# A change to a kernel

A Trainium2 kernel in raw Bass. Each change is traced through the code before it is run; then its result is given, and at the end why.

## The inputs

From the reference program:

~~~python
D_MODEL = 1024
BATCH = 1
SEQ = 256
DEPTH = 1
DEC_BATCH = 8
DEC_SEQ = 4
PAST_LEN = 2048
PAGE_SIZE = 128
RW_HEADS = 8
RW_HEAD_DIM = 64
RW_WIDTH = RW_HEADS * RW_HEAD_DIM
DECAY_LORA = 64
ICLR_LORA = 64
GATE_LORA = 128
RW_PROJ = 3 * RW_WIDTH + DECAY_LORA + ICLR_LORA + GATE_LORA
GN_EPS = 64e-5
CONV_WIDTH = D_MODEL - RW_WIDTH
CONV_GROUPS = 8
CONV_K = 31
LN_EPS = 1e-5
MIX_WIDTH = RW_WIDTH + CONV_WIDTH
IN_PROJ = RW_PROJ + 2 * CONV_WIDTH
N_MEM = 256
X_HEADS = 4
X_HEAD_DIM = D_MODEL // X_HEADS
ATTN_SCALE = X_HEAD_DIM ** -0.5
N_EXPERTS = 32
TOP_K = 4
D_EXPERT = D_MODEL
SWIGLU_LIMIT = 7.0
SWIGLU_ALPHA = 1.702
NORM_EPS = 1e-5
kernel_name = "hybrid_rwkv7_conformer_memxattn_moe_step"
~~~

The reference program's inputs, by name, type and shape:

~~~text
x_prompt: float32 [1, 256, 1024]
x_sample: float32 [8, 4, 1024]
mem_prompt: float32 [1, 256, 1024]
state_shift: float32 [1, 8, 1792]
state_wkv: float32 [1, 8, 8, 64, 64]
state_conv: float32 [1, 8, 30, 512]
cache_mem_k: float32 [1, 8, 256, 4, 256]
cache_mem_v: float32 [1, 8, 256, 4, 256]
g_mix: float32 [1, 1024]
w_in: float32 [1, 1024, 2816]
mu_shift: float32 [1, 1792]
w0: float32 [1, 512]
w_decay_up: float32 [1, 64, 512]
a0: float32 [1, 512]
w_iclr_up: float32 [1, 64, 512]
w_glora_up: float32 [1, 128, 512]
k_k: float32 [1, 512]
k_a: float32 [1, 512]
r_k: float32 [1, 8, 64]
gn_g: float32 [1, 512]
gn_b: float32 [1, 512]
dw_w: float32 [1, 31, 512]
dw_b: float32 [1, 512]
cln_g: float32 [1, 512]
cln_b: float32 [1, 512]
w_out: float32 [1, 1024, 1024]
g_xattn: float32 [1, 1024]
g_mem: float32 [1, 1024]
w_q: float32 [1, 1024, 1024]
w_mk: float32 [1, 1024, 1024]
w_mv: float32 [1, 1024, 1024]
w_o: float32 [1, 1024, 1024]
g_moe: float32 [1, 1024]
w_router: float32 [1, 1024, 32]
b_router: float32 [1, 32]
w_moe_gate: float32 [1, 32, 1024, 1024]
b_moe_gate: float32 [1, 32, 1024]
w_moe_up: float32 [1, 32, 1024, 1024]
b_moe_up: float32 [1, 32, 1024]
w_moe_down: float32 [1, 32, 1024, 1024]
b_moe_down: float32 [1, 32, 1024]
g_final: float32 [1024]
~~~

## The kernel

This version passes the check below. Parts that the changes do not touch are left out, as marked.

~~~python
from contextlib import ExitStack
import concourse.bass as bass
from concourse import mybir
F32 = mybir.dt.float32
I32 = mybir.dt.int32
ALU = mybir.AluOpType
ACT = mybir.ActivationFunctionType
AX = mybir.AxisListType
P = 128
D = 1024
KT = D // P
SEQ = 256
NB, NT = 8, 4
TOK = SEQ + NB * NT
TT = 3
TAIL = TOK - 2 * 128
NE, TOPK = 32, 4
CAP = 64
ROUNDS = -(-TOK // CAP)
PAIRS = NE // 2
PARTS = 5
# ... lines 22 to 26 left out
BIASED = 6
# ... lines 28 to 57 left out
    at = [f[:2] for f in FRONT].index((name, part))
# ... lines 59 to 75 left out
def used_up_to(load):
    return OPENED + sum(frees(l % 12 // 2, l % 2) for l in range(load + 1))
# ... lines 78 to 84 left out
def stored(l, w, c, last=False):
# ... lines 86 to 91 left out
def build(nc, A, O):
    with ExitStack() as ctx:
# ... lines 94 to 97 left out
        def part(base, at, *dims):
            n = 1
            for d in dims:
                n *= d
            a = base[:, at:at + n]
            names = "abcd"[:len(dims)]
            if len(dims) == 1:
                return a
            return a.rearrange(f"p ({' '.join(names)}) -> p {' '.join(names)}", **dict(zip(names, dims)))
        SLOT = 4 * D
# ... lines 108 to 110 left out
        arena = sb("arena", [P, 27096])
        xT = sb("xT", [P, KT, TT * P])
# ... lines 113 to 130 left out
        ident, ones, mean64, istack = C("ident"), C("ones"), C("mean64"), C("istack")
# ... lines 132 to 142 left out
        memV = part(arena, 6400, 2, D)
# ... lines 144 to 160 left out
        probs = part(arena, 13056, 8, MEM)
        probsT = part(arena, 15104, 2, 2, 4 * P)
        osam = part(arena, 17152, MEM)
        ssam = arena[:, 17408:17664]
        rs_mem = arena[:, 16536:16792]
# ... lines 166 to 172 stand in the diff
        b_gate = arena[0:NE, 13056:14080]
        b_up = arena[NE:2 * NE, 13056:14080]
        b_down = arena[2 * NE:3 * NE, 13056:14080]
        gf_tail = ring[:, 4 * SLOT + D:4 * SLOT + D + 256]
        h_tail = arena[0:2 * TAIL, 14080:14592]
        h_tok = part(arena, 14592, 2, D)
        hexT = (part(arena, 16640, 4, 2, CAP), part(arena, 17152, 4, 2, CAP))
        gT = part(arena, 17664, 2, TOK)
        x_tail = part(arena, 17664, KT, TAIL)
        logit_parts = arena[:, 16640:16640 + TOK]
        combT = arena[2 * NE:3 * NE, 18240:18528]
        one_e = part(arena, 12928, 2, CAP)[0:2 * NE]
        pick = part(arena, 10752, TT, 2, CAP)
        wpick = part(arena, 11136, TT, 2, 2, CAP)
        ye = (arena[:, 11904:12416], arena[:, 12416:12928])
        after_x = xT[:, :, :].rearrange("p k t -> p (k t)")
        xe = part(after_x, 0, KT, 2, CAP)
        gmin, sig, ug, hid = (after_x[:, at:at + 512] for at in (1024, 1536, 2048, 2560))
        y_out = (after_x[:, 2048:3072], after_x[:, 0:1024])
        w_r = part(arena, 18528, KT, NE)
        b_r = const[:, 640:672]
        logit = part(const, 672, TT, NE + TOPK)
        top8 = part(const, 780, TT, 8)
        others = part(const, 804, TT, NE + TOPK)
# ... lines 197 to 199 left out
        mask = part(const, 912, TT, NE)
        comb = part(const, 1008, TT, NE + 2)
        pos = part(const, 1110, TT, NE + 2)
# ... lines 203 to 207 left out
        load = const[:, 1221:1222]
        sq_half = const[:, 1222:1226]
# ... lines 210 to 212 left out
        before, iota = C("before"), C("iota")
        before32, first32, lane32 = C("before32"), C("first32"), C("lane32")
# ... lines 215 to 247 left out
        def p_alone(m, b, h):
            return arena[:, (m * XH + h) * 288 + b * 32:(m * XH + h) * 288 + b * 32 + 32]
        def QB(n):
            return QBp[:, n, :, :] if n < NC - 1 else bt[:, :, 0:P]
        ps = ctx.enter_context(nc.psum_tensor("ps", [P, 8, 512], F32))
# ... lines 253 to 259 stand in the diff
            mk_ps mk_out mv_ps mv_out prep mix_b v_ps v_out cm_ps cm_out tok_ps tok_out filled x0t x0_ps x0_out
            m0_ready m_ready z_ps z_out xz_ps x_add ws_ps ws_out u_ps u_out ys_ps y_out st_ps s0_out
            sf_ps wf smp_ps smp_out um_ready sd_ps snew yc cc cnorm csig mix_done
            conv wout_ps xres q_ps q_out s_ps s_max s_exp s_norm pt_ps pt_out o_ps o_out
            sk_ps ss_max ss_exp ss_norm st2_ps st2_out sv_ps so_out so_ps oT_out wo_ps xres2 osent conv_sent state_sent dve_c
            xt_done ssq_done logit_ps max_done exp_done mask_done pos_ps route_set htok_ready
            route_ready
            used pick_ready disp_done xe_ready one_ready gate_done g_ready sig_ready up_done wpickT_done gT_ready hid_ready hT_done hT_ready
            ye_ready scat_done y_added comb_ready combT_ps combT_ready tail_ps piece0 piece1 piece2 out_ready out_sent round_pos dve_m""".split()
        S = {n: sem(n) for n in NAMES}
# ... lines 270 to 272 left out
        def counted(eng):
            n = {}
            def tell(name, ins, wait=True):
                ins.then_inc(S[name], 1)
# ... lines 277 to 280 left out
        class Chain:
            def __init__(self, eng, s, base=0):
                self.eng, self.s, self.base, self.n = eng, s, base, 0
            def __call__(self, ins):
                ins.then_inc(self.s, 1)
# ... lines 286 to 288 left out
        def _(sp):
            sp.dma_start(xT[:, 0:4, 0:TOK], A["xT"][:, 0:4, :]).then_inc(S["x_in"], 16)
            sp.dma_start(vec[:, :], A["vec"]).then_inc(S["piece2"], 16)
            sp.dma_start(ring[:, 0:D], A["w_in"][0][:, 0:D]).then_inc(S["piece0"], 16)
            sp.dma_start(xT[:, 4:, 0:TOK], A["xT"][:, 4:, :]).then_inc(S["x_in2"], 16)
            sp.dma_start(ring[:, D:2 * D], A["w_in"][0][:, D:2 * D]).then_inc(S["piece1"], 16)
            sp.dma_start(ring[:, 2 * D:SLOT], A["w_in"][0][:, 2 * D:]).then_inc(slot_in[0], 16)
# ... lines 296 to 342 left out
            def final_rows(r):
                sp.wait_ge(S["used"], r * (USED * PAIRS) + used_up_to(load_of(PAIRS - 1, 1, 0)))
                sp.dma_start(gf_row, A["g_final_row"].broadcast_to([P, D])).then_inc(S["ext_ld"], 16)
                for d in range(4):
                    sp.dma_start(gf_tail[TAIL * d:TAIL * (d + 1)], A["g_final_row"][:, 256 * d:256 * (d + 1)].broadcast_to([TAIL, 256])).then_inc(S["ext_ld"], 16)
            def wait_used(r, load):
                q, n, c = load // 12, load % 12 // 2, load % 2
                if frees(n, c):
                    sp.wait_ge(S["used"], r * (USED * PAIRS) + used_up_to(load))
                else:
                    sp.wait_ge(S["up_done" if n in (1, 3) else "down_done"], r * (2 * PAIRS) + (2 * q + 1 + (n in (3, 5))))
            def experts(r, q):
                opening, last = isinstance(r, int) and q == 0, q == PAIRS - 1
                for n, (w, p) in enumerate(MATRICES):
                    e = 2 * q + p
                    if q in WHOLE:
                        load = load_of(q, n, 1)
                        i = slot_of(load)
                        wait_used(r, load - SLOTS)
                        sp.dma_start(whole_slot(i), w[e, :, :]).then_inc(slot_in[i], 16)
                        continue
                    for c in range(2):
                        load = load_of(q, n, c)
# ... lines 366 to 371 left out
                        elif not (opening and n == 5):
                            wait_used(r, load - SLOTS)
                        if opening and i == RING:
                            small()
                        if last and n == 5:
                            for k in range(4):
                                sp.dma_start(weights(i)[:, k * D:(k + 1) * D], src[:, k * D:(k + 1) * D]).then_inc(S[LAST_ROWS[c][k]] if k < 3 else slot_in[i], 16)
                        elif opening and n == 5:
                            for k in range(4):
                                sp.wait_ge(S["used"], 4 * c + k + 1)
                                sp.dma_start(weights(i)[:, k * D:(k + 1) * D], src[:, k * D:(k + 1) * D]).then_inc(S["x_in"] if k < 3 else slot_in[i], 16)
# ... lines 383 to 386 left out
            def results(r):
                for n, (dst, src) in enumerate(RESULTS):
                    sp.wait_ge(S["out_ready"], r * PARTS + n + 1)
# ... lines 390 to 393 left out
            sp.wait_ge(S["route_ready"], 2)
            n = sp.value_load(load_i[0:1, 0:1], min_val=0, max_val=TOK)
            results(0)
            with sp.If(n > CAP):
                with sp.Fori(1, ROUNDS) as r:
                    with sp.If(n > r * CAP):
# ... lines 400 to 403 left out
                        sp.wait_ge(S["out_sent"], r * (16 * PARTS) + 16 * PARTS)
                        sp.sem_inc(S["router_in"], 1)
            sp.wait_ge(S["out_sent"], 16 * PARTS)
# ... lines 407 to 409 left out
        def rounds(eng, step, closing, next_round=None):
# ... lines 411 to 413 left out
            eng.wait_ge(S["route_ready"], 2)
# ... lines 415 to 478 left out
        def _(pe):
# ... lines 480 to 484 left out
            def mm(out, lhsT, rhs, start=True, stop=True):
                return nc.tensor.matmul(out, lhsT, rhs, start=start, stop=stop)
# ... lines 487 to 547 left out
            def mem_piece(i):
                if i < 16:
                    m, first, steps = i // 2, 4 * (i % 2), 4
# ... lines 551 to 554 left out
                else:
                    m, first, steps = (i - 16) // 4, 2 * (i % 4), 2
# ... lines 557 to 637 left out
            def X(o, l, n, w, c):
# ... lines 639 to 643 left out
            for l, _ in enumerate(LEVELS):
# ... lines 645 to 665 left out
                for n in range(ns):
# ... lines 667 to 671 left out
                    for at in range(len(straight)):
                        for bank, (w, c) in ((b, straight[at]), (b + 1, crossed[at])):
                            for h in range(2):
                                o = half(h, side(l, c))
                                x, y_ = X(o, l, n, 1, c), Z(o, l, n, c)
# ... lines 677 to 764 left out
            def group_mean(late):
                pe.wait_ge(S["y_out"], 4 if late else 3)
# ... lines 767 to 812 left out
            for n in range(NC - 1):
# ... lines 814 to 829 left out
                if n:
                    pe.wait_ge(S["y_out"], n)
# ... lines 832 to 861 left out
            def x_squares():
                take(7)
                pe.wait_ge(S["h_done"], 3 * KT + 2)
                mm(ps[:, 7, 0:TOK], ones, xsq[:, 0, :]).then_inc(S["sum_ps"], 1)
# ... lines 866 to 888 left out
            for half_ in range(2):
                pe.wait_ge(S["s_norm"], 4 * half_ + 4)
                for m in range(2):
                    for h in range(2):
                        for t in range(2):
                            last = nc.tensor.transpose(ps[:, 2 * half_ + m, (2 * h + t) * P:(2 * h + t + 1) * P],
                                                       probs[:, 4 * half_ + 2 * h + t, m * P:(m + 1) * P], ident)
# ... lines 896 to 904 left out
            for m in range(2):
                last = nc.tensor.transpose(ps[:, 5, m * P:(m + 1) * P], ssam[:, m * P:(m + 1) * P], ident)
# ... lines 907 to 910 left out
            for n in range(4):
                i, f = front_fill("cache_v", n)
                vals = part(ring, i * SLOT, 2, 2, D)
# ... lines 914 to 921 left out
            for d in range(2):
                last = nc.tensor.transpose(ps[:, 7, d * P:(d + 1) * P], osam[:, d * P:(d + 1) * P], ident)
# ... lines 924 to 929 left out
            def route(ks, fresh):
                for i, k in enumerate(ks):
                    pe.wait_ge(S["xres2"], k + 1)
                    nc.tensor.matmul(psD[NE * i:NE * (i + 1), 0:TOK], w_r[:, k, :], xT[:, k, 0:TOK], start=fresh, stop=False, skip_group_check=True)
            def route_last(k):
                pe.wait_ge(S["xres2"], k + 1)
                for i in range(4):
                    ts = slice(i * TOK // 4, (i + 1) * TOK // 4)
                    last = nc.tensor.matmul(psD[NE * i:NE * (i + 1), ts], w_r[:, k, :], xT[:, k, ts], start=False, stop=True, skip_group_check=True)
                last.then_inc(S["sum_ps"], 1)
            def logits():
                pe.wait_ge(S["sq_done"], 9 + KT)
                for j in range(2):
                    nc.tensor.matmul(psT[:, j * NE:(j + 1) * NE], logit_parts[:, j * P:(j + 1) * P], lane32, start=False, stop=True, skip_group_check=True)
                for d in range(2):
                    last = nc.tensor.matmul(psT[TAIL * d:TAIL * (d + 1), 2 * NE:3 * NE], logit_parts[:, SEQ:TOK], lane32,
                                            start=False, stop=True, skip_group_check=True)
                return last
            def square_sums(src, first, last):
                for j in range(2):
                    nc.tensor.matmul(psT[:, TT * NE + j:TT * NE + j + 1], src[:, j * P:(j + 1) * P], ones[:, 0:1],
                                     start=(first and j == 0), stop=last, skip_group_check=True)
                for d in range(4):
                    nc.tensor.matmul(psT[TAIL * d:TAIL * (d + 1), TT * NE + 2:TT * NE + 3], src[:, SEQ:TOK], ones[:, 0:1],
                                     start=False, stop=last, skip_group_check=True)
# ... lines 955 to 959 left out
            square_sums(sqsum, True, False)
            route_last(KT - 1)
            pe.wait_ge(S["xsq"], KT)
            square_sums(sqx[:, KT - 1, :], False, True)
# ... lines 964 to 970 stand in the diff
                    last = mm(psU[TAIL * d:TAIL * (d + 1), k * P:(k + 1) * P], xT[:, 4 * d + k, SEQ:TOK], ident)
            last.then_inc(S["xt_done"], 1)
            pe.wait_ge(S["mask_done"], 2)
            pe.wait_ge(S["route_set"], 2)
            ranks = psG[:, 0:TT * NE].rearrange("p (j e) -> p j e", e=NE)
            nc.tensor.matmul(ranks[:, 0:2, :], before, mask[:, 0:2, :], start=True, stop=False, skip_group_check=True)
            nc.tensor.matmul(ranks[:, 1:3, :], ones, mask[:, 0, :].unsqueeze(1).broadcast_to([P, 2, NE]), start=False, stop=False, skip_group_check=True)
            nc.tensor.matmul(ranks[:, 2, :], ones, mask[:, 1, :], start=False, stop=False, skip_group_check=True)
            nc.tensor.matmul(ranks[:, 2, :], before32, mask[:, 2, :], start=False, stop=True, skip_group_check=True).then_inc(S["pos_ps"], 1)
            AT = (slice(0, CAP), slice(CAP, P))
            def product(out, lhs, r, q, n, ks, fresh, done=None, swap=False):
                opening, pieces, whole = isinstance(r, int) and q == 0, q == PAIRS - 1 and n == 5, q in WHOLE
                for k in ks:
                    load = load_of(q, n, k // 4)
                    i = slot_of(load)
                    if pieces and k % 4 < 3:
                        pe.wait_ge(S[LAST_ROWS[k // 4][k % 4]], r * 16 + (48 if k == 2 else 32))
                    elif whole and k == 0 or not whole and k % 4 == 0 or pieces and k % 4 == 3:
                        come = slot_of(asked(load))
                        pe.wait_ge(slot_in[come], r * (16 * PER_ROUND[come]) + 16 * (FRONT_FILLS[come] + landings(asked(load))))
                    if opening and n == 0 and k == 4:
                        pe.wait_ge(S["xe_ready"], 2)
                    if opening and n == 5 and k == 0:
                        pe.wait_ge(S["x_in"], 16 + 6 * 16)
                    for h in range(2):
                        last = nc.tensor.matmul(out[AT[h ^ swap], :], lhs(k), part(weights(i), 0, 4, D)[:, k % 4, h * 512:(h + 1) * 512],
                                                start=(fresh and k == 0), stop=(k == KT - 1), skip_group_check=True)
# ... lines 998 to 1001 left out
            def biases(p):
                for out, b, o in ((psG, b_gate, slice(0, NE)), (psU, b_up, slice(NE, 2 * NE))):
                    for h in range(2):
                        last = nc.tensor.matmul(out[AT[h], :], one_e[o, p, :], b[:, h * 512:(h + 1) * 512],
                                                start=(out is psU), stop=(out is psG), skip_group_check=True)
                last.then_inc(S["gate_done"], 1)
            def turn_hid(p):
# ... lines 1009 to 1014 stand in the diff
                        o = slice(TAIL * d, TAIL * (d + 1))
                        nc.tensor.matmul(to[:, (4 * d + k) * P:(4 * d + k + 1) * P], h_tail[o, k * P:(k + 1) * P], pick[o, 2, :, :],
                                         start=(k == 0), stop=False, skip_group_check=True)
                for k in range(KT):
                    for j in range(2):
                        last = nc.tensor.matmul(to[:, k * P:(k + 1) * P], h_tok[:, j, k * P:(k + 1) * P], pick[:, j, :, :],
                                                start=False, stop=(j == 1), skip_group_check=True)
                    if halves and k == 3:
                        last.then_inc(S["xt_done"], 1)
                last.then_inc(S["disp_done"], 1)
            pe.wait_ge(S["pick_ready"], 2)
# ... lines 1026 to 1046 stand in the diff
                for d in range(4):
                    last = nc.tensor.matmul(psD[TAIL * d:TAIL * (d + 1), 0:256], gT[:, d // 2, SEQ:TOK], ye[d // 2][:, d % 2 * 256:(d % 2 + 1) * 256],
                                            start=True, stop=not biased, skip_group_check=True)
                if biased:
                    for d in range(4):
                        last = nc.tensor.matmul(psD[TAIL * d:TAIL * (d + 1), 0:256], combT[:, SEQ:TOK], b_down[:, 256 * d:256 * (d + 1)],
                                                start=False, stop=True, skip_group_check=True)
                last.then_inc(S["scat_done"], 1)
# ... lines 1055 to 1062 stand in the diff
                    last.then_inc(S["scat_done"], 1)
            def step(r, q, s):
                first, last = q == 0, q == PAIRS - 1
                def multiply(out, lhs, n, ks, fresh, done=None, swap=False):
                    product(out, lhs, r, q, n, ks, fresh, done, swap)
                def in_xe(p):
                    return lambda k: xe[:, k, p, :]
                def in_hT(p):
                    return lambda k: hexT[p][:, k % 4, k // 4, :]
                opening = isinstance(s, int) and first
                biased = isinstance(s, int) and q == BIASED
                half, rest = range(KT // 2), range(KT // 2, KT)
                if opening:
                    pe.wait_ge(S["xe_ready"], 1)
                else:
                    pe.wait_ge(S["xe_ready"], r * TURNED + (2 if first else q + 3))
                multiply(psG, in_xe(0), 0, range(KT), True)
                if not first:
                    scatter(s - 1, biased=biased)
# ... lines 1082 to 1085 left out
                biases(0)
                multiply(psU, in_xe(0), 1, range(KT), False, "up_done")
                if not first:
                    scatter_tile(1, biased=biased)
                pe.wait_ge(S["g_ready"], 2 * s + 1)
                if first:
# ... lines 1092 to 1115 stand in the diff
                multiply(psD, in_hT(0), 4, rest, True, "down_done")
                if not last:
# ... lines 1118 to 1124 stand in the diff
                    scatter(s)
                    scatter_tile(1)
            def closing(r):
                pe.wait_ge(S["ssq_done"], r * 7 + 1)
                for d in range(4):
                    last = nc.tensor.matmul(psG[TAIL * d:TAIL * (d + 1), 0:1], lane32, ssq[:, 2:3], start=True, stop=True)
                last.then_inc(S["tail_ps"], 1)
            for pair in range(PAIRS):
                step(0, pair, pair)
            pe.wait_ge(S["route_ready"], 2)
            n = pe.value_load(load_i[0:1, 0:1], min_val=0, max_val=TOK)
            closing(0)
            with pe.If(n > CAP):
                with pe.Fori(1, ROUNDS) as r:
                    with pe.If(n > r * CAP):
                        next_round(r)
                        for pair in range(PAIRS):
                            step(r, pair, r * PAIRS + pair)
                        closing(r)
        @block.scalar
        def _(act):
            a = nc.scalar
            tell = counted(act)
            def copy(out, in_, scale=1.0):
                return a.activation(out, in_, ACT.Copy, scale=scale)
# ... lines 1150 to 1152 left out
            tell("sq_done", a.activation(mix[:, 0:4, :], xT[:, 0:4, 0:TOK], ACT.Square), False)
            act.wait_ge(S["x_in2"], 16)
            tell("sq_done", a.activation(mix[:, 4:, :], xT[:, 4:, 0:TOK], ACT.Square), False)
# ... lines 1156 to 1160 left out
            inv_root((S["sum_ps"], 1), rs[:, :], ps[:, 6, 0:TOK], 1.0 / D, 0)
# ... lines 1162 to 1164 left out
            for i, c in enumerate(W_IN_ORDER):
# ... lines 1166 to 1168 left out
                if c < RW:
                    tell("p_out", copy(pext[:, c, 1:1 + SEQ], ps[:, i % 8, 0:SEQ]), False)
                    tell("p_out", copy(pext[:, c, 1 + SEQ:].rearrange("p (b t) -> p b t", b=NB)[:, :, 1:],
                                       ps[:, i % 8, SEQ:TOK].rearrange("p (b t) -> p b t", b=NB)), False)
                else:
# ... lines 1174 to 1177 left out
                    if j == 1:
                        inv_root((S["sum_ps"], 2), rs_mem, ps[:, 7, 0:MEM], 1.0 / D, 0)
# ... lines 1180 to 1189 left out
            for c in range(CT):
                act.wait_ge(S["lora_ps"], 2 * CT + c + 1)
                tell("g_done", copy(gate[:, c, :], ps[:, c, 0:TW]), False)
# ... lines 1193 to 1201 left out
            def mem_key(m):
                act.wait_ge(S["mk_ps"], m + 1)
                tell("mk_out", copy(memK[:, m, :], ps[:, m % 4 if m < 6 else 7, 0:MEM]), False)
            def mem_value(m):
                act.wait_ge(S["mv_ps"], m + 1)
                tell("mv_out", copy(memV[:, m % 2, (m // 2) * 512:(m // 2 + 1) * 512], ps[:, 6, :]), False)
# ... lines 1208 to 1211 left out
            tell("v_out", copy(Vtok.rearrange("p n c i -> p (n c i)"), ps[:, 4:7, :].rearrange("p b f -> p (b f)")[:, 0:NC * 256]))
            for n in range(NC):
                act.wait_ge(S["tok_ps"], n + 1)
                src = ps[:, 4 + n % 2, :].rearrange("p (w c j) -> p w c j", w=2, c=CT)
                copy(QB(n)[:, :, CH:], src[:, 0, :, :])
                tell("tok_out", copy(QK[:, n, :, 2 * CH:], src[:, 1, :, :]), False)
            for n in range(NC):
# ... lines 1219 to 1221 left out
                tell("x0_out", copy(XX[:, n, 1, 1:3, :].rearrange("p c t -> p (c t)"), ps[:, b + 1, 0:128]), False)
            nb = 0
            for l, _ in enumerate(LEVELS):
# ... lines 1225 to 1227 left out
                for n in range(ns):
# ... lines 1229 to 1231 left out
                    if l == len(LEVELS) - 1 or n == NC - 1:
                        tell("x_add", copy(XX[:, n, 1, :, :].rearrange("p (b c) t -> p b (c t)", b=2), ps[:, b:b + 2, 0:128]), False)
                    else:
                        tell("x_add", copy(XX[:, n, :, :, :].rearrange("p b c t -> p b (c t)"), ps[:, b:b + 2, 0:256]), False)
# ... lines 1236 to 1240 left out
            def evacuate_w(n):
                act.wait_ge(S["ws_ps"], n + 1)
                tell("ws_out", copy(Wsb.rearrange("p c i -> p (c i)"), ps[:, 0, 0:256]), False)
# ... lines 1244 to 1267 left out
            for m in range(KT):
                act.wait_ge(S["xres"], m + 1)
                tell("sq_done", a.activation(xsq[:, m, :], xT[:, m, 0:TOK], ACT.Square), False)
            inv_root((S["sum_ps"], 11), rs[:, :], ps[:, 7, 0:TOK], 1.0 / D, 0)
# ... lines 1272 to 1279 left out
            tell("pt_out", copy(probsT[:, 0].rearrange("p m f -> p (m f)"), ps[:, 0:2, :].rearrange("p b f -> p (b f)")), False)
            act.wait_ge(S["st2_ps"], 1)
            for m in range(2):
                last = copy(part(arena, m * XH * 288, XH, NB, 36)[:, :, :, 0:NT],
                            ps[:, 5, m * P:(m + 1) * P].rearrange("p (h b t) -> p h b t", h=XH, b=NB))
            tell("st2_out", last, False)
            def outputs(h):
                act.wait_ge(S["o_ps"], h + 1)
                tell("o_out", copy(mix[:, 2 * h:2 * h + 2, 0:SEQ], ps[:, h, :].rearrange("p (d t) -> p d t", d=2)), False)
# ... lines 1289 to 1291 left out
            tell("so_out", copy(osam, ps[:, 6, 0:MEM]), False)
            outputs(2)
            act.wait_ge(S["so_ps"], 1)
            for d in range(2):
                last = copy(mix.rearrange("p (h d) t -> p h d t", d=2)[:, :, d, SEQ:TOK],
# ... lines 1297 to 1299 left out
            for m in range(KT):
                act.wait_ge(S["xres2"], m + 1)
                tell("xsq", a.activation(sqx[:, m, 0:TOK], xT[:, m, 0:TOK], ACT.Square), False)
# ... lines 1303 to 1305 left out
            a.activation(rstd, psT[:, TT * NE:TT * NE + TT], ACT.Sqrt, scale=1.0 / D, bias=eps[:, 0:1]).then_inc(S["root"], 1)
            act.wait_ge(S["root"], 9)
            for j in range(2):
                act.wait_ge(S["xt_done"], j + 1)
                copy(h_tok[:, j, :], (psX, psY)[j], rstd[:, j:j + 1]).then_inc(S["htok_ready"], 1)
            act.wait_ge(S["xt_done"], 3)
            copy(h_tail, psU[0:2 * TAIL, :], rstd[0:2 * TAIL, 2:3]).then_inc(S["htok_ready"], 1)
            act.wait_ge(S["max_done"], 1)
# ... lines 1314 to 1324 stand in the diff
                    nc.scalar.activation(sig, gmin, ACT.Sigmoid, scale=1.702).then_inc(S["sig_ready"], 1)
# ... lines 1326 to 1337 stand in the diff
                copy(ye[0][0:CAP], psD[0:CAP])
                copy(ye[1][CAP:P], psD[CAP:P]).then_inc(S["ye_ready"], 1)
# ... lines 1340 to 1361 stand in the diff
        @block.vector
        def _(dve):
            v = nc.vector
            tell = counted(dve)
# ... lines 1366 to 1369 left out
            def link(ins):
                tell("dve_c", ins)
            MUL, ADD, SUB = ALU.mult, ALU.add, ALU.subtract
            dve.wait_ge(S["x_in"], 16)
            dve.wait_ge(S["piece2"], 16)
            for k in range(4):
                tell("h_done", v.tensor_scalar(xg[:, k, :], xT[:, k, 0:TOK], V("g_mix", k), None, MUL), False)
# ... lines 1377 to 1379 left out
            for k in range(4, KT):
                tell("h_done", v.tensor_scalar(xg[:, k, :], xT[:, k, 0:TOK], V("g_mix", k), None, MUL), False)
# ... lines 1382 to 1388 left out
            norm(1, xT, hT, rs[:, :], TOK, "g_mix", "h_done")
# ... lines 1390 to 1425 left out
            def conv_sample(c):
# ... lines 1427 to 1431 left out
                link(v.tensor_reduce(ys, prod.rearrange("p b t k -> p (b t) k"), AX.X, ADD))
# ... lines 1433 to 1540 left out
                tell("y_out", v.tensor_copy(yT[:, :, n * CH:(n + 1) * CH], ps[:, 2, 0:256].rearrange("p (c t) -> p c t", c=CT)), False)
# ... lines 1542 to 1606 left out
            dve.wait_ge(S["y_out"], 3)
# ... lines 1608 to 1631 left out
            for m in range(KT):
                dve.wait_ge(S["wout_ps"], m + 1)
                tell("xres", tt(xT[:, m, 0:TOK], xT[:, m, 0:TOK], ps[:, m, 0:TOK], ADD))
                tell("h_done", v.tensor_scalar(hT[:, m, :], xT[:, m, 0:TOK], V("g_x", m), None, MUL), False)
# ... lines 1636 to 1648 left out
            for half_ in range(2):
                us = slice(4 * half_, 4 * half_ + 4)
                dve.wait_ge(S["s_ps"], half_ + 1)
                link(v.tensor_reduce(amax[:, us], ps[:, 2 * half_:2 * half_ + 2, :].rearrange("p h (t m) -> p (h t) m", t=2), AX.X, ALU.max))
                tell("s_max", v.tensor_scalar(amax[:, us], amax[:, us], -1.0 / 16, None, MUL), False)
            for half_ in range(2):
                us = slice(4 * half_, 4 * half_ + 4)
# ... lines 1656 to 1660 left out
            link(v.tensor_reduce(amax[:, 8:9], ps[:, 4, 0:MEM], AX.X, ALU.max))
# ... lines 1662 to 1667 left out
            for m in range(KT):
                dve.wait_ge(S["wo_ps"], m + 1)
                tell("xres2", tt(xT[:, m, 0:TOK], xT[:, m, 0:TOK], ps[:, m % 6, 0:TOK], ADD), False)
# ... lines 1671 to 1678 left out
            v.tensor_copy(logit_parts, psD[:, 0:TOK]).then_inc(S["sq_done"], 1)
            link = Chain(dve, S["dve_m"])
            def pipelined(*ins):
                for i in ins:
                    i.then_inc(S["dve_m"], 1)
                link.n += len(ins)
                dve.wait_ge(S["dve_m"], link.n)
            TILES = ((slice(0, P), 0), (slice(0, P), 1), (slice(0, 2 * TAIL), 2))
# ... lines 1687 to 1690 left out
            pipelined(*[stt(logit[rows, j, 0:NE], psT[rows, j * NE:(j + 1) * NE], rstd[rows, j:j + 1], b_r[rows], MUL, ADD) for rows, j in TILES])
# ... lines 1692 to 1694 left out
            tell("mask_done", tt(mask[:, 0:2, :], logit[:, 0:2, 0:NE], others[:, 0:2, 0:NE], ALU.is_gt), False)
            tell("mask_done", tt(mask[0:2 * TAIL, 2, :], logit[0:2 * TAIL, 2, 0:NE], others[0:2 * TAIL, 2, 0:NE], ALU.is_gt), False)
            for rows, j in ((slice(0, P), slice(0, 2)), (slice(0, 2 * TAIL), slice(2, 3))):
# ... lines 1698 to 1702 left out
            link(stt(pos[:, :, 0:NE], psG[:, 0:TT * NE].rearrange("p (j e) -> p j e", e=NE), 1.0, mask[:, :, :], ADD, MUL))
            def picks(q, p):
                return nc.vector.tensor_tensor(pick[:, :, p, :], iota[:, 0:CAP].unsqueeze(1).broadcast_to([P, TT, CAP]),
                                               pos[:, :, bass.ds(2 * q + p, 1)].broadcast_to([P, TT, CAP]), ALU.is_equal)
# ... lines 1707 to 1709 left out
            link(tt(comb[:, :, 0:NE], comb[:, :, 0:NE], mask[:, :, :], MUL))
            link(v.tensor_reduce(esum, comb[:, :, 0:NE], AX.X, ADD))
            link(v.tensor_scalar(esum, esum, 1e-30, None, ALU.max))
            link(v.reciprocal(esum, esum))
            tell("comb_ready", tt(comb[:, :, 0:NE], comb[:, :, 0:NE], esum.unsqueeze(2).broadcast_to([P, TT, NE]), MUL))
            PICKS, LINKS = 2, 4
            per_round = (PAIRS - 1) * PICKS + PAIRS * LINKS + 3
            def weigh(q):
                for p in range(2):
                    for h in range(2):
                        last = nc.vector.tensor_tensor(wpick[:, :, h, h ^ p, :], pick[:, :, p, :],
                                                       comb[:, :, bass.ds(2 * q + p, 1)].broadcast_to([P, TT, CAP]), ALU.mult)
                last.then_inc(S["pick_ready"], 1)
            def turn_first(r):
                dve.wait_ge(S["disp_done"], r * PAIRS + 1)
                for p in range(2):
                    nc.vector.tensor_tensor(xe[:, :, p, :], psDT.rearrange("p (k a t) -> p k a t", k=KT, a=2)[:, :, p, :],
# ... lines 1727 to 1733 stand in the diff
                def turn(ks, p):
                    return nc.vector.tensor_tensor(xe[:, ks, p, :], whole[:, ks, p, :],
                                                   g_moe[:, ks].unsqueeze(2).broadcast_to([P, ks.stop - ks.start, CAP]), ALU.mult)
                dve.wait_ge(S["xt_done"], 4)
                turn(slice(0, 4), 0).then_inc(S["xe_ready"], 1)
                dve.wait_ge(S["disp_done"], 1)
                turn(slice(4, KT), 0).then_inc(S["xe_ready"], 1)
# ... lines 1741 to 1747 stand in the diff
            turn_first_by_banks()
            dve.wait_ge(S["pick_ready"], 2)
# ... lines 1750 to 1756 stand in the diff
                for p in range(2):
                    picks(0, p).then_inc(S["pick_ready"], 1)
                turn_first(r)
                dve.wait_ge(S["pick_ready"], r * PICKED + 2)
                weigh(0)
# ... lines 1762 to 1773 stand in the diff
                    ins = nc.vector.tensor_copy(one_e[:, p, :], lane32[0:2 * NE, bass.ds(2 * q + p, 1)].broadcast_to([2 * NE, CAP]))
                ins.then_inc(S["one_ready"], 1)
                def gate(p):
                    dve.wait_ge(S["gate_done"], 2 * s + p + 1)
                    nc.vector.tensor_scalar(gmin, psG, 7.0, None, ALU.min).then_inc(S["g_ready"], 1)
                def swiglu(p):
                    dve.wait_ge(S["g_ready"], 2 * s + p + 1)
                    dve.wait_ge(S["up_done"], 2 * s + p + 1)
                    link(nc.vector.tensor_scalar(ug, psU, 7.0, -7.0, ALU.min, ALU.max))
                    link(nc.vector.scalar_tensor_tensor(ug, ug, 1.0, gmin, ALU.add, ALU.mult))
                    dve.wait_ge(S["sig_ready"], 2 * s + p + 1)
                    nc.vector.tensor_tensor(hid, ug, sig, ALU.mult).then_inc(S["hid_ready"], 1)
                if not first:
                    add_up(s - 1)
# ... lines 1788 to 1799 stand in the diff
                    dve.wait_ge(S["dve_m"], link.base + link.n)
                    weigh(q + 1)
                swiglu(1)
                if not last:
                    turn_xe(r * PAIRS + (q + 2))
                dve.wait_ge(S["down_done"], 2 * s + 2)
# ... lines 1806 to 1816 stand in the diff
                        at = slice(h * 512, h * 512 + 512) if j < 2 else slice(0, 256)
                        stt(out[:, at], y_[:, at], ssq[:, j:j + 1], g_[:, at], MUL, MUL).then_inc(S["out_ready"], 1)
            rounds(dve, step, closing, next_round)
def constants():
# ... lines 1821 to 1823 left out
        at, n = CONST[name]
# ... lines 1825 to 1827 left out
    put("ident", p == t)
    put("ones", 1)
# ... lines 1830 to 1842 left out
    put("before32", (p // TAIL == t // TAIL) & (p % TAIL < t % TAIL))
    put("first32", np.broadcast_to(p < TAIL, (P, P)))
    put("lane32", p % TAIL == np.arange(TAIL)[None, :])
    return c
def kernel(**inputs):
# ... lines 1848 to 1856 left out
    def quarters(w):
        return w.reshape(NE, KT, P, D).transpose(0, 2, 1, 3).reshape(NE, P, KT * D)
    xT = np.concatenate([a["x_prompt"][0], a["x_sample"].reshape(-1, D)]).T.reshape(KT, P, TOK).transpose(1, 0, 2)
# ... lines 1860 to 1865 left out
    arr = {
        "xT": xT, "const": constants(), "vec": vec,
# ... lines 1868 to 1875 left out
        "cache_v": a["cache_mem_v"][0].reshape(4, 2, 2, P, D).transpose(0, 3, 1, 2, 4).reshape(4, P, -1),
        "g_final_row": a["g_final"].reshape(1, D),
# ... lines 1878 to 1890 left out
    O = {k: nc.dram_tensor("out_" + k, s, F32, kind="ExternalOutput").ap() for k, s in dict(
        y=(P, 2, D), y_tail=(P, 256), shift=(P, RW, 1 + NB), conv=(P, CT, EXT - SEQ), state_p=(P, CT, CH),
        state_s=(P, CT, NB, CH), mem_k=(P, KT, MEM), mem_v=(P, 2, D)).items()}
    build(nc, A, O)
    r = run(nc, [feed], core_ids=[0]).results[0]
    y = r["out_y"].transpose(1, 0, 2).reshape(SEQ, D)
    y_tail = r["out_y_tail"].reshape(4, TAIL, 256).transpose(1, 0, 2)
# ... lines 1898 to 1902 left out
    mk = r["out_mem_k"].transpose(2, 1, 0).reshape(1, MEM, XH, D // XH)
    mv = r["out_mem_v"].transpose(1, 0, 2).reshape(1, MEM, XH, D // XH)
    return (y.reshape(1, SEQ, D), y_tail.reshape(NB, NT, D), shift[None, 0:1], sp[None], conv[None, 0:1],
            mk[None], mv[None], shift[None, 1:], ss[None], conv[None, 1:])
~~~

## The check

Each version is built for the chip and then run in the instruction-level simulator with its race detector on. The run must end, and the outputs must be finite and agree with the reference within bounds. A version can fail by a data race, a semaphore race, a deadlock, NaN or inf, wrong values, a read of memory that it has not written, or a refusal by the build. The simulator fills memory that was never written with NaN and refuses most reads of bytes that still belong to an earlier tile. The race detector takes semaphore waits and drains, with what follows from them, as order. Queue order serves between TensorE's matmuls and transposes, except in the row-tile case below; on another engine it does not order a compute instruction's write after an earlier compute instruction's read, whatever the distance. It also counts as data races, when nothing orders them, two engines on one PSUM bank and 32-partition quadrant, reads included; two matmuls from different row tiles of one tiling mode into one bank and quadrant; and two Pool instructions in which different Q7 cores both read or both write the same 16 partitions, the cores being counted from each operand's start partition. A wait on an engine's compute instruction covers its earlier compute instructions. Most reads of SBUF or PSUM bytes last written under another tensor's name are refused, padding included.

## Change 1, to the kernel above

~~~diff
--- before.py
+++ after.py
@@ -166,7 +166,6 @@
         mem_sq = part(arena, 4352, KT, MEM)
         x_sum = part(arena, 18104, 2, TOK)
         taps_of = [part(arena, at, NB, NT, TAPS) for at in (15544, 16824)]
-        y = part(arena, 8448, 2, D)
         y_tail = arena[:, 8192:8448]
         sq_tail = arena[:, 10496:10752]
         gf_row = ring[:, 4 * SLOT:4 * SLOT + D]
@@ -253,7 +252,9 @@
         psX = ps[:, 0:2, :].rearrange("p b f -> p (b f)")
         psY = ps[:, 2:4, :].rearrange("p b f -> p (b f)")
         psG, psU, psD, psT = (ps[:, b, :] for b in (4, 5, 6, 7))
+        psGU = ps[:, 4:6, :].rearrange("p b f -> p (b f)")
         psDT = ps[:, 6:8, :].rearrange("p b f -> p (b f)")
+        psY_of = (psX, psY)
         INV = NC + (len(LEVELS) - 1) * (NC - 1)
         NAMES = """x_in2 router_in wr_ready xsq down_done sum_ps x_in const_in mem_in lora_in shift_ld ext_ld sq_done log root kk_max h_done mem_h
             pool_i p_ps p_out z_done convgate u_done tl lora_ps sw_done a_done g_done kk_done scan cumex exps pc_done
@@ -964,7 +965,8 @@
             logits().then_inc(S["logit_ps"], 1)
             for j in range(2):
                 for k in range(KT):
-                    last = nc.tensor.transpose((psX, psY)[j][:, k * P:(k + 1) * P], xT[:, k, j * P:(j + 1) * P], ident)
+                    last = nc.tensor.matmul(psY_of[j][:, k * P:(k + 1) * P], xT[:, k, j * P:(j + 1) * P], ident,
+                                            start=(k % 4 == 0), stop=True, skip_group_check=True)
                 last.then_inc(S["xt_done"], 1)
             for k in range(4):
                 for d in range(2):
@@ -1009,6 +1011,10 @@
                 for j in range(4):
                     last = nc.tensor.transpose(psT[:, j * P:(j + 1) * P], hid[:, j * P:(j + 1) * P], ident)
                 last.then_inc(S["hT_done"], 1)
+            def turn_wpick(to, p):
+                for j in range(TT):
+                    last = nc.tensor.transpose(to[:, j * P:(j + 1) * P], wpick[:, j, p, :, :].rearrange("t a c -> t (a c)"), ident)
+                last.then_inc(S["wpickT_done"], 1)
             def dispatch(to, halves=False):
                 for k in range(4):
                     for d in range(2):
@@ -1026,21 +1032,22 @@
             pe.wait_ge(S["htok_ready"], 3)
             dispatch(psDT, halves=True)
             def tail_and_load():
-                pe.wait_ge(S["y_added"], 2)
+                pe.wait_ge(S["xe_ready"], 3)
                 pe.wait_ge(S["htok_ready"], 4)
                 for k in range(2):
                     for d in range(4):
-                        last = mm(psX[TAIL * d:TAIL * (d + 1), k * P:(k + 1) * P], x_tail[:, 2 * d + k, :], ident)
+                        last = mm(psD[TAIL * d:TAIL * (d + 1), k * P:(k + 1) * P], x_tail[:, 2 * d + k, :], ident)
                 last.then_inc(S["xt_done"], 1)
                 for i in range(TT):
-                    last = mm(psY[:, 0:NE], first32 if i == 2 else ones, mask[:, i, :], i == 0, i == TT - 1)
+                    last = mm(psT[:, 0:NE], first32 if i == 2 else ones, mask[:, i, :], i == 0, i == TT - 1)
                 last.then_inc(S["pos_ps"], 1)
             def next_round(r):
-                pe.wait_ge(S["y_added"], r * (PAIRS * PARTS) + 3)
+                pe.wait_ge(S["y_added"], r * PAIRS + 1)
+                pe.wait_ge(S["out_ready"], r * PARTS)
                 pe.wait_ge(S["pick_ready"], r * PICKED + 2)
                 dispatch(psDT)
             def scatter(s, biased=False):
-                pe.wait_ge(S["gT_ready"], s + 1)
+                pe.wait_ge(S["gT_ready"], 2 * s + 2)
                 pe.wait_ge(S["ye_ready"], 3 * s + 3)
                 if biased:
                     pe.wait_ge(S["combT_ready"], 1)
@@ -1055,8 +1062,8 @@
                 scatter_tile(0, biased)
             def scatter_tile(j, biased=False):
                 for h in range(2):
-                    out = (psY, psX)[j][:, h * 512:(h + 1) * 512]
-                    last = nc.tensor.matmul(out, gT[:, h, j * P:(j + 1) * P], ye[h], start=True, stop=not biased, skip_group_check=True)
+                    out = psY_of[j][:, h * 512:(h + 1) * 512]
+                    last = nc.tensor.matmul(out, gT[:, h, j * P:(j + 1) * P], ye[h], start=False, stop=not biased, skip_group_check=True)
                     if biased:
                         last = nc.tensor.matmul(out, combT[:, j * P:(j + 1) * P], b_down[:, h * 512:(h + 1) * 512],
                                                 start=False, stop=True, skip_group_check=True)
@@ -1092,24 +1099,23 @@
                     pe.wait_ge(S["xe_ready"], r * TURNED + 3)
                 multiply(psG, in_xe(1), 2, half, True)
                 pe.wait_ge(S["hid_ready"], 2 * s + 1)
-                pe.wait_ge(S["y_added"], s * PARTS + 3)
-                turn_hid(0)
                 if opening:
                     pe.wait_ge(S["route_ready"], 2)
-                for p in range(2):
-                    for j in range(TT):
-                        ins = nc.tensor.transpose(psY[:, p * 512 + j * P:p * 512 + (j + 1) * P],
-                                                  wpick[:, j, p, :, :].rearrange("t a c -> t (a c)"), ident)
-                ins.then_inc(S["wpickT_done"], 1)
+                turn_hid(0)
+                pe.wait_ge(S["y_added"], s + 1)
+                turn_wpick(psD, 0)
+                multiply(psG, in_xe(1), 2, rest, True)
+                pe.wait_ge(S["hT_ready"], 2 * s + 1)
+                turn_wpick(psT, 1)
+                biases(1)
+                multiply(psU, in_xe(1), 3, range(KT), False, "up_done")
                 if opening:
                     pe.wait_ge(S["comb_ready"], 1)
+                    pe.wait_ge(S["g_ready"], 2)
                     for j in range(2):
-                        mm(psX[2 * NE:3 * NE, j * P:(j + 1) * P], comb[:, j, 0:NE], ident)
-                    mm(psX[2 * NE:3 * NE, SEQ:TOK], comb[0:TAIL, 2, 0:NE], ident[0:TAIL, 0:TAIL]).then_inc(S["combT_ps"], 1)
-                multiply(psG, in_xe(1), 2, rest, True)
-                biases(1)
-                multiply(psU, in_xe(1), 3, range(KT), False, "up_done")
-                pe.wait_ge(S["hT_ready"], 2 * s + 1)
+                        mm(psG[2 * NE:3 * NE, j * P:(j + 1) * P], comb[:, j, 0:NE], ident)
+                    mm(psG[2 * NE:3 * NE, SEQ:TOK], comb[0:TAIL, 2, 0:NE], ident[0:TAIL, 0:TAIL]).then_inc(S["combT_ps"], 1)
+                pe.wait_ge(S["gT_ready"], 2 * s + 2)
                 multiply(psD, in_hT(0), 4, half, True)
                 pe.wait_ge(S["hid_ready"], 2 * s + 2)
                 turn_hid(1)
@@ -1118,7 +1124,7 @@
                     pe.wait_ge(S["pick_ready"], r * PICKED + q + 4)
                     if opening:
                         pe.wait_ge(S["combT_ready"], 1)
-                    dispatch(psX)
+                    dispatch(psGU)
                 pe.wait_ge(S["hT_ready"], 2 * s + 2)
                 multiply(psT, in_hT(1), 5, range(KT), True, "down_done", swap=True)
                 if last:
@@ -1314,11 +1320,9 @@
             for j in range(TT):
                 rows = slice(0, P if j < 2 else 2 * TAIL)
                 nc.scalar.activation(comb[rows, j, 0:NE], logit[rows, j, 0:NE], ACT.Exp, bias=ntop[rows, j:j + 1]).then_inc(S["exp_done"], 1)
-            for j in range(2):
-                copy(y[:, j, :], (psX, psY)[j]).then_inc(S["y_added"], 1)
             copy(x_tail, xT[:, :, SEQ:TOK]).then_inc(S["htok_ready"], 1)
             act.wait_ge(S["xt_done"], 5)
-            copy(y_tail, psX[:, 0:256]).then_inc(S["y_added"], 1)
+            copy(y_tail, psD[:, 0:256]).then_inc(S["y_added"], 1)
             def step(r, q, s, first=False, last=False):
                 def gated(p):
                     act.wait_ge(S["g_ready"], 2 * s + p + 1)
@@ -1326,12 +1330,13 @@
                     act.wait_ge(S["hT_done"], 2 * s + p + 1)
                     copy(hexT[p].rearrange("p a b c -> p (a b c)"), psT).then_inc(S["hT_ready"], 1)
                 gated(0)
-                act.wait_ge(S["wpickT_done"], s + 1)
-                copy(gT, psY.rearrange("p (a t) -> p a t", a=2)[:, :, 0:TOK]).then_inc(S["gT_ready"], 1)
+                for p in range(2):
+                    act.wait_ge(S["wpickT_done"], 2 * s + p + 1)
+                    copy(gT[:, p, :], (psD, psT)[p][:, 0:TOK]).then_inc(S["gT_ready"], 1)
+                gated(1)
                 if isinstance(s, int) and first:
                     act.wait_ge(S["combT_ps"], 1)
-                    copy(combT, psX[2 * NE:3 * NE, 0:TOK]).then_inc(S["combT_ready"], 1)
-                gated(1)
+                    copy(combT, psG[2 * NE:3 * NE, 0:TOK]).then_inc(S["combT_ready"], 1)
                 if last:
                     a.activation(dummy, eps[:, 0:1], ACT.Sqrt)
                 act.wait_ge(S["down_done"], 2 * s + 1)
@@ -1340,22 +1345,25 @@
                 act.wait_ge(S["down_done"], 2 * s + 2)
                 copy(ye[0][CAP:P], psT[CAP:P]).then_inc(S["ye_ready"], 1)
             def closing(r):
-                at = r * (PAIRS * PARTS) + ((PAIRS - 1) * PARTS + 3)
+                end = r * PAIRS + PAIRS
                 unread = (arena[:, 22328:22584], sig, arena[:, 16640:17152], arena[:, 17152:17664], arena[:, 22584:23096])
                 def square(n, x, total):
-                    act.wait_ge(S["y_added"], at + n + 1)
+                    if n == 0:
+                        act.wait_ge(S["y_added"], end + 1)
+                    else:
+                        act.wait_ge(S["scat_done"], (end - 1) * PARTS + n + 1)
                     a.activation(unread[n], x, ACT.Square, accum_out=total).then_inc(S["ssq_done"], 1)
                 def root(out, total, bias):
                     a.activation(out, total, ACT.Sqrt, scale=1.0 / D, bias=bias).then_inc(S["root"], 1)
                 square(0, y_tail, ssq[:, 2:3])
                 for j in range(2):
-                    square(2 * j + 1, y[:, j, 0:512], sq_half[:, 2 * j:2 * j + 1])
+                    square(2 * j + 1, psY_of[j][:, 0:512], sq_half[:, 2 * j:2 * j + 1])
                     act.wait_ge(S["ssq_done"], r * 7 + 3 * j + 2)
                     a.activation(sq_bias[:, j:j + 1], sq_half[:, 2 * j:2 * j + 1], ACT.Identity, scale=1.0 / D, bias=eps[:, 0:1]).then_inc(S["ssq_done"], 1)
                     if j:
                         act.wait_ge(S["tail_ps"], r + 1)
                         root(ssq[:, 2:3], psG[:, 0:1], eps[:, 0:1])
-                    square(2 * j + 2, y[:, j, 512:D], sq_half[:, 2 * j + 1:2 * j + 2])
+                    square(2 * j + 2, psY_of[j][:, 512:D], sq_half[:, 2 * j + 1:2 * j + 2])
                     act.wait_ge(S["ssq_done"], r * 7 + 3 * j + 4)
                     root(ssq[:, j:j + 1], sq_half[:, 2 * j + 1:2 * j + 2], sq_bias[:, j:j + 1])
             rounds(act, step, closing)
@@ -1727,7 +1735,7 @@
                                             g_moe.unsqueeze(2).broadcast_to([P, KT, CAP]), ALU.mult).then_inc(S["xe_ready"], 1)
             def turn_xe(done):
                 dve.wait_ge(S["disp_done"], done)
-                nc.vector.tensor_tensor(xe.rearrange("p k a c -> p k (a c)"), psX.rearrange("p (k t) -> p k t", k=KT),
+                nc.vector.tensor_tensor(xe.rearrange("p k a c -> p k (a c)"), psGU.rearrange("p (k t) -> p k t", k=KT),
                                         g_moe.unsqueeze(2).broadcast_to([P, KT, 2 * CAP]), ALU.mult).then_inc(S["xe_ready"], 1)
             def turn_first_by_banks():
                 whole = psDT.rearrange("p (k a t) -> p k a t", k=KT, a=2)
@@ -1741,7 +1749,7 @@
                 turn(slice(0, KT), 1).then_inc(S["xe_ready"], 1)
             def largest_load():
                 dve.wait_ge(S["pos_ps"], 2)
-                v.tensor_reduce(load, psY[:, 0:NE], AX.X, ALU.max).then_inc(S["route_ready"], 1)
+                v.tensor_reduce(load, psT[:, 0:NE], AX.X, ALU.max).then_inc(S["route_ready"], 1)
                 dve.wait_ge(S["route_ready"], 1)
                 v.tensor_copy(load_i[:, :], load).then_inc(S["route_ready"], 1)
             dve.wait_ge(S["htok_ready"], 4)
@@ -1750,7 +1758,7 @@
             weigh(0)
             base = link.n
             def next_round(r):
-                dve.wait_ge(S["y_added"], r * (PAIRS * PARTS) + 3)
+                dve.wait_ge(S["y_added"], r * PAIRS + 1)
                 dve.wait_ge(S["out_sent"], r * (16 * PARTS))
                 nc.vector.tensor_scalar(pos[:, :, 0:NE], pos[:, :, 0:NE], -float(CAP), None, ALU.add).then_inc(S["round_pos"], 1)
                 dve.wait_ge(S["round_pos"], r)
@@ -1762,12 +1770,6 @@
             def add_up(s):
                 dve.wait_ge(S["scat_done"], s * PARTS + 1)
                 nc.vector.tensor_tensor(y_tail, y_tail, psD[:, 0:256], ALU.add).then_inc(S["y_added"], 1)
-                add_tile(s, 0)
-            def add_tile(s, j):
-                for h in range(2):
-                    at = slice(h * 512, (h + 1) * 512)
-                    dve.wait_ge(S["scat_done"], s * PARTS + (2 * j + h + 2))
-                    nc.vector.tensor_tensor(y[:, j, at], y[:, j, at], (psY, psX)[j][:, at], ALU.add).then_inc(S["y_added"], 1)
             def step(r, q, s, first=False, last=False):
                 link = Chain(dve, S["dve_m"], r * per_round + (base + q * (PICKS + LINKS)))
                 for p in range(2):
@@ -1788,12 +1790,10 @@
                 gate(0)
                 if isinstance(s, int) and first:
                     largest_load()
-                if not first:
-                    add_tile(s - 1, 1)
                 swiglu(0)
                 gate(1)
                 if not last:
-                    dve.wait_ge(S["wpickT_done"], s + 1)
+                    dve.wait_ge(S["wpickT_done"], 2 * s + 2)
                     for p in range(2):
                         picks(q + 1, p).then_inc(S["dve_m"], 1)
                     link.n += 2
@@ -1806,11 +1806,10 @@
                 v.tensor_copy(ye[1][0:CAP], psT[0:CAP]).then_inc(S["ye_ready"], 1)
                 if last:
                     add_up(s)
-                    add_tile(s, 1)
             def closing(r):
                 link = Chain(dve, S["dve_m"], r * per_round + (base + (PAIRS - 1) * PICKS + PAIRS * LINKS))
                 dve.wait_ge(S["ext_ld"], r * (16 * 5) + (64 + 16 * 8))
-                for n, (j, y_, g_, out) in enumerate(((0, y[:, 0, :], gf_row, y_out[0]), (2, y_tail, gf_tail, sq_tail), (1, y[:, 1, :], gf_row, y_out[1]))):
+                for n, (j, y_, g_, out) in enumerate(((0, psX, gf_row, y_out[0]), (2, y_tail, gf_tail, sq_tail), (1, psY, gf_row, y_out[1]))):
                     dve.wait_ge(S["root"], r * 3 + (n + 10))
                     link(v.reciprocal(ssq[:, j:j + 1], ssq[:, j:j + 1]))
                     for h in range(1 if j == 2 else 2):
~~~

### Trace

1. The hunks, in order.
- The SBUF `y` goes away. `psGU` (banks 4-5) and `psY_of` are added.
- The x transposes become matmuls by `ident`, with `start=(k % 4 == 0)`.
- `turn_wpick` is new.
- `tail_and_load` moves from psX/psY to psD/psT, behind `xe_ready` 3.
- PE `next_round` waits for `y_added` and `out_ready`.
- `scatter` waits for `gT_ready` 2s+2.
- `scatter_tile` adds into banks 0-3 with `start=False`.
- The step is reordered: wpick halves go to psD and psT, combT to psG, dispatch to psGU.
- ACT drops its y copies, splits the gT copy, and squares straight from PSUM.
- DVE loses `add_tile`, reads psGU and psT, and closes from psX/psY.

2. Does accumulation in banks 0-3 start correctly? For j=0, k=0 the start clears bank 0's bits and writes columns 0-127. k=1,2,3 find clear bits and overwrite. k=4 does the same for bank 1. psY matches in banks 2 and 3. The Trainium skill's PSUM page says a matmul without `first_mm` adds where the bit is set. After this every column's bit is set on all quadrants, so `start=False` scatters add onto x. The product is lhsT.T @ ident, so it gives tokens by features as the transpose did.

3. Does anything else start a group in banks 0-3 afterwards? Tail goes to psD, load to psT, wpick to psD/psT, combT to psG, dispatch to psGU or psDT, and h_tail's source to psU. Lines 1082-1085 are left out, presumably holding the call of `tail_and_load`; its body is printed and touches only banks 6 and 7. The accumulators survive.

4. h_tok reads psX/psY on ACT. PE waits `htok_ready` 3 before `dispatch(psDT, halves=True)`, and the first scatter into psX comes in step 1. Ordered.

5. `tail_and_load`: DVE reads psDT in three turns, which raise `xe_ready` to 1, 2, 3; PE waits for 3. `xt_done` counts 1, 2, 3, 4 (halved dispatch) and 5 (tail), as ACT expects. ACT's y_tail copy raises `y_added` to 1, and psD's next writer waits `y_added` s+1 = 1. psT's load is read by `largest_load`; PE waits `route_ready` 2 before `turn_hid(0)` writes psT. DVE runs `largest_load` after `gate(0)` and before `swiglu(0)`, needing only pos_ps 2, so no cycle forms.

6. wpick at s=0, readiness: `weigh(0)` precedes `largest_load` on DVE, so `route_ready` 2 covers it. At s=5, PE had waited `pick_ready` 8 in step 4, which is `weigh(5)`. In later rounds at q=0, `hid_ready` 2s+1 follows `weigh(0)` on DVE.

7. psD and psT within step s. Scatter(s-1) writes psD's tail after `ye_ready` 3s. `add_up(s-1)` makes `y_added` s+1; PE waits exactly that before `turn_wpick(psD, 0)`. `turn_wpick(psT, 1)` waits `hT_ready` 2s+1, ACT's copy of psT. ACT then copies both, `gT_ready` 2s+1 and 2s+2. PE waits 2s+2 before multiplying into psD, and `turn_hid(1)` follows. At s=15 the numbers are 16, 31, 32. No bank is rewritten under a reader.

8. ACT order: gated(0), gT 0, gT 1, gated(1), combT. gated(1) needs g_ready 2s+2, which needs gate_done from `biases(1)`. PE reaches that after `turn_wpick(psT, 1)`, which needs only gated(0). The combT matmuls wait g_ready 2, needing DVE's gate(1) alone. ACT finishes gated(1) after PE's `turn_hid(1)`, which comes after those matmuls. No circle.

9. combT in psG: gate(1) has read psG by g_ready 2. The copy ends at `combT_ready` 1, awaited before `dispatch(psGU)`. Does dispatch overrun swiglu(1)? `turn_hid(1)` waited `hid_ready` 2s+2, past DVE's reads of psG and psU. Its two tail row tiles (partitions 0 and 32) write bank 4 and bank 5 separately. The next psG write waits `xe_ready` q+3, the turn that reads psGU. At q=1 that is 4 = 3 + one `turn_xe`. Closed.

10. SBUF reuse: gT overlays x_tail, but ACT writes it after wpickT_done 1, later on PE than the tail read. gT's previous reader, `scatter_tile(1)` of s-1, precedes wpickT_done 2s+1. wpick is overwritten after wpickT_done 2s+2. `pick` is read by weigh(q), an older DVE instruction that the same wait covers through PE.

11. Which orders did `add_tile` supply? y_tail is read and rewritten by successive `add_up`s. PE's `y_added` s+1 wait precedes scatter(s), so scat_done for s implies the previous addition has landed. gmin, ug, sig and hid are ordered through gate_done and up_done, which follow PE's hid_ready waits. These orders remain.

12. Closing, round 0: `y_added` reaches 1+16 = 17 = end+1. scat_done before s=15 is 75; the tail gives 76, the tile halves 77, 78, 79, 80. ACT waits 75+n+1 for n=1..4, giving 77..80, matching banks 0..3. Unread targets over hexT lie after all PE products.

13. ACT and DVE on the same bank: root 10 follows square 2 through ssq_done 4, so DVE reads psX while ACT is on psY. Root 11 concerns the tail. Root 12 follows square 4 through ssq_done 7, and only then DVE reads psY. PE's psG tail sum is apart. Each `stt` has one PSUM tensor and one SBUF tensor, which VectorE permits.

14. Next round, r=1: PE waits y_added 17, out_ready 5 and pick_ready. Outputs number 2+1+2 = 5, so psX/psY are read before any new scatter, and ACT's psG read lies before root 11. psDT is free: add_up read psD, and ye copies preceded scatter. disp_done totals 16 per round, and DVE waits 17. DVE's closing does not need PE's next round, so the new out_ready wait cannot hang. Since y stays unnormalised in PSUM, rounds keep adding properly.

15. Semaphore races: y_added has ACT's one increment, then DVE's; DVE's first follows a PE scatter that followed PE's wait for 1. Other changed counters each have one incrementing engine.

16. Forecast: no fault was found. The riskiest access is the `start=False` scatter into banks 0-3 with ACT and DVE reading them in closing. `start=(k % 4 == 0)` closes the values, and `pe.wait_ge(S["out_ready"], r * PARTS)` closes the reuse. What remains is risk in lines left out.

Verdict before the run: it passes the check (chance of passing: 85 in 100).

### Result

The version passed the check. It also gave the right result on a Trainium2 chip.

## Why change 1 passed

A near version failed with a data race:

~~~text
PsumBankConflict: PSUM bank conflict (core 0): Activation READ(ps) and the earlier PE WRITE(ps) both use PSUM bank 6, partitions 0-31, and nothing orders them: the earlier instruction is PE instruction #1835 and engine Activation is only synchronized with PE instructions through #1832.
Prior Instruction I-3123 :  PE Matmult out=[dt.float32@ps_set+3328:[[4096, 128], [1, 32]]] in=[dt.float32@const_set+976:[[1588, 128], [1, 32]], dt.float32@const_set+1428:[[1588, 128], [1, 128]]] start_tensor_calc=False stop_tensor_calc=True tile_size=(128, 128) tile_position=(0, 0)  update:S[pos_ps]++1
[cut]
~~~

From that version to this one:

~~~diff
--- before.py
+++ after.py
@@ -1040,5 +1040,5 @@
                 last.then_inc(S["xt_done"], 1)
                 for i in range(TT):
-                    last = mm(psD[:, 256:256 + NE], first32 if i == 2 else ones, mask[:, i, :], i == 0, i == TT - 1)
+                    last = mm(psT[:, 0:NE], first32 if i == 2 else ones, mask[:, i, :], i == 0, i == TT - 1)
                 last.then_inc(S["pos_ps"], 1)
             def next_round(r):
@@ -1100,7 +1100,7 @@
                 multiply(psG, in_xe(1), 2, half, True)
                 pe.wait_ge(S["hid_ready"], 2 * s + 1)
-                turn_hid(0)
                 if opening:
                     pe.wait_ge(S["route_ready"], 2)
+                turn_hid(0)
                 pe.wait_ge(S["y_added"], s + 1)
                 turn_wpick(psD, 0)
@@ -1750,5 +1750,5 @@
             def largest_load():
                 dve.wait_ge(S["pos_ps"], 2)
-                v.tensor_reduce(load, psD[:, 256:256 + NE], AX.X, ALU.max).then_inc(S["route_ready"], 1)
+                v.tensor_reduce(load, psT[:, 0:NE], AX.X, ALU.max).then_inc(S["route_ready"], 1)
                 dve.wait_ge(S["route_ready"], 1)
                 v.tensor_copy(load_i[:, :], load).then_inc(S["route_ready"], 1)
~~~

The easiest place to break was the new use of banks 6 and 7 at the opening. After `xt_done` reaches 5, Activation runs `copy(y_tail, psD[:, 0:256])`, while TensorE goes straight on to the three load-count matmuls. No wait stands between them. The near version wrote those counts to `psD[:, 256:256 + NE]`. The message's `@ps_set+3328` is 6 × 512 + 256, so bank 6. It names the Activation read and the PE write that raises the semaphore `pos_ps`. The columns are disjoint, but the check's rule counts two engines on one bank and quadrant. The PSUM skill page likewise says such a pair collides even at disjoint columns.

Here the counts go to `psT[:, 0:NE]`, bank 7. `pe.wait_ge(S["xe_ready"], 3)` has put Vector's reads of both banks before it. Bank 6 is next written by `turn_wpick(psD, 0)`, behind `pe.wait_ge(S["y_added"], s + 1)`, which the tail copy satisfies at 1. The move creates one new duty: `turn_hid(0)` writes bank 7, where `largest_load` reads. `pe.wait_ge(S["hid_ready"], 2 * s + 1)` already meets it, since Vector runs `largest_load` before `swiglu(0)`; `pe.wait_ge(S["route_ready"], 2)` now also stands before `turn_hid(0)`; the near version had it after. That order without the moved wait was not run.

The trace in hindsight. The forecast was right. Step 5 decided it: it placed tail and load in different banks, then named both waits, `y_added` at 1 and `route_ready` 2. The last step called the scatter into banks 0 to 3 riskier; the near version broke in bank 6 instead. Step 13 is false in "Each `stt` has one PSUM tensor and one SBUF tensor": of the five, four read psX or psY, and the tail's reads `y_tail` and `gf_tail`, both in SBUF. Step 3 guessed where the unseen call of `tail_and_load` stands. The pass settles for the tested inputs that the unprinted lines do no harm; whether the extra rounds ran is not shown.

To carry over. When a result is moved to spare columns of a PSUM bank, check by bank and quadrant which engine may still be reading there. After moving it to another bank, check that the new bank's next writer waits for its reader.
